# A change to a kernel

A Trainium2 kernel in Tile for eight cores. Each change is traced through the code before it is run; then its result is given, and at the end why.

## The inputs

From the reference program:

~~~python
D_MODEL = 1024
BATCH = 1
SEQ = 1024
DEPTH = 2
N_A = DEPTH // 2
N_B = DEPTH - N_A
HEAD_DIM = 64
N_HEADS = D_MODEL // HEAD_DIM
N_META = 16
BLOCK = 128
PAD = BLOCK - N_META
D_DECAY_LORA = max(32, int(round(1.8 * D_MODEL ** 0.5 / 32)) * 32)
D_AAA_LORA = max(32, int(round(1.8 * D_MODEL ** 0.5 / 32)) * 32)
D_MV_LORA = max(32, int(round(1.3 * D_MODEL ** 0.5 / 32)) * 32)
D_GATE_LORA = max(32, int(round(0.6 * D_MODEL ** 0.8 / 32)) * 32)
D_FF = int(math.ceil(8 * D_MODEL / 3 / 256)) * 256
CONV_WIDTH = 3
GN_EPS = 64e-5
RMS_EPS = 1e-6
kernel_name = "yoco_rwkv7_stickbreaking_hybrid"
~~~

The reference program's inputs, by name, type and shape, before any split over the cores:

~~~text
x: bfloat16 [1, 1024, 1024]
meta_tokens: bfloat16 [16, 1024]
norm_mix_g: bfloat16 [2, 1024]
norm_ffn_g: bfloat16 [2, 1024]
ffn_up: bfloat16 [2, 1024, 5632]
ffn_conv_w: bfloat16 [2, 3, 5632]
ffn_conv_b: bfloat16 [2, 5632]
ffn_down: bfloat16 [2, 2816, 1024]
rw_mix: bfloat16 [1, 6, 1024]
rw_wr: bfloat16 [1, 1024, 1024]
rw_wk: bfloat16 [1, 1024, 1024]
rw_wv: bfloat16 [1, 1024, 1024]
rw_wo: bfloat16 [1, 1024, 1024]
rw_w0: bfloat16 [1, 1024]
rw_w1: bfloat16 [1, 1024, 64]
rw_w2: bfloat16 [1, 64, 1024]
rw_a0: bfloat16 [1, 1024]
rw_a1: bfloat16 [1, 1024, 64]
rw_a2: bfloat16 [1, 64, 1024]
rw_g1: bfloat16 [1, 1024, 160]
rw_g2: bfloat16 [1, 160, 1024]
rw_kk: bfloat16 [1, 1024]
rw_ka: bfloat16 [1, 1024]
rw_rk: bfloat16 [1, 16, 64]
rw_lnx_g: bfloat16 [1, 1024]
rw_lnx_b: bfloat16 [1, 1024]
rw_v0: bfloat16 [0, 1024]
rw_v1: bfloat16 [0, 1024, 32]
rw_v2: bfloat16 [0, 32, 1024]
kv_norm_g: bfloat16 [1024]
sb_wk: bfloat16 [1024, 1024]
sb_wv: bfloat16 [1024, 1024]
sb_wq: bfloat16 [1, 1024, 1024]
sb_wo: bfloat16 [1, 1024, 1024]
final_norm_g: bfloat16 [1024]
~~~

## The kernel

This version passes the check below. Parts that the changes do not touch are left out, as marked.

~~~python
from contextlib import ExitStack
import numpy as np
import concourse.bass as bass
from concourse import mybir
from concourse.kernels.custom_comms.mesh import tile_mesh_alltoall_device
from concourse.libnrt import PhysicalAddress, get_dma_mask_from_physical, logical_to_physical_core_id
AF = mybir.ActivationFunctionType
OP = mybir.AluOpType
BF = mybir.dt.bfloat16
HF = mybir.dt.float16
F32 = mybir.dt.float32
G8 = [list(range(8))]
L, D, NM, T, NC_ = 1040, 1024, 16, 130, 8
E0 = T + 4
E1 = T + 2
FF, F2 = 2816, 5632
C = 64
NCH = 17
LP = NCH * C
NPAIR = 9
LN2 = float(np.log(2.0))
GN_EPS, RMS_EPS = 64e-5, 1e-6
def input_shard_spec():
    ax = ("core_a", "core_b", "hbm")
    return {
        "rw_kk": (None, ax),
        "rw_ka": (None, ax),
        "rw_rk": (None, ax, None),
        "rw_lnx_g": (None, ax),
        "rw_lnx_b": (None, ax),
    }
# ... lines 32 to 50 left out
def kernel(tc, ins, outs):
    nc = tc.nc
    V, A, P, PE = nc.vector, nc.scalar, nc.gpsimd, nc.tensor
# ... lines 54 to 56 left out
    def evac(out, in_):
        flip[0] ^= 1
        if flip[0]:
            A.copy(out, in_)
        else:
            V.tensor_copy(out, in_)
# ... lines 63 to 66 left out
    with cpool as cp, wpool as wp:
        def slab_rows(w2d, k0, n=4, gate=None, gate_fn=None):
            t = wp.tile([128, 4, 1024], BF, name="slab", tag="slab")
            if gate is not None:
                (gate_fn or P.tensor_copy)(t[0:1, 0, 0:1], gate)
            nc.sync.dma_start(out=t[:, 0:n, :], in_=w2d[k0 * 128:(k0 + n) * 128, :].rearrange("(k p) n -> p k n", p=128))
            return t
        def slab_cols(w2d, c0, gate=None):
            t = wp.tile([128, 8, 512], BF, name="slabc", tag="slab")
            if gate is not None:
                P.tensor_copy(t[0:1, 0, 0:1], gate)
            nc.sync.dma_start(out=t[:], in_=w2d[:, c0:c0 + 512].rearrange("(k p) n -> p k n", p=128))
            return t
        def two(w2d, gate=None, gate_fn=None):
            return [slab_rows(w2d, 0, gate=gate, gate_fn=gate_fn), slab_rows(w2d, 4)]
        def ksl(slabs, kt, m):
            return slabs[kt // 4][:, kt % 4, m * 128:(m + 1) * 128]
        cst = cp.tile([128, cnp.shape[1]], HF, name="cst")
        A.dma_start(out=cst[:, 0:128], in_=cdram[:, 0:128])
        A.preload_act_table_set("natural_log_exp_and_others")
        def cc(name):
            o, n = coff[name]
            return cst[:, o:o + n]
        ident = cc("ident")
        identb = cp.tile([128, 128], BF, name="identb")
        V.tensor_copy(identb[:], ident)
        ones = cp.tile([128, 128], BF, name="ones")
        V.memset(ones[:], 1.0)
        mb = cp.tile([128, E0], BF, name="mb")
        V.memset(mb[:], 1.0)
        V.memset(mb[:, 0:2], 0.0)
        epsr = cp.tile([128, 1], F32, name="epsr")
        V.memset(epsr[:], RMS_EPS)
        epsg = cp.tile([128, 1], F32, name="epsg")
        V.memset(epsg[:], GN_EPS)
        bkk = cp.tile([128, 1], F32, name="bkk")
        V.memset(bkk[:], 10.0 * LN2)
        H = cp.tile([128, 8, E0], F32, name="H")
        VT = cp.tile([128, 112], F32, name="VT")
        CV = [cp.tile([128, 4, 44], F32, name=f"CV{i}") for i in range(2)]
        YG = cp.tile([128, 4 + LP], HF, name="YG")
# ... lines 108 to 111 left out
        for nme in "kvrg":
            rcv[nme] = rp.tile([128, LP], HF, name=f"r_{nme}")
            P.memset(rcv[nme][:, L:LP], 0.0)
        rwa = rp.tile([128, 2, LP], HF, name="r_wa")
# ... lines 116 to 118 left out
        AR = p1.tile([128, 2, LP], BF, name="AR")
        ARc = AR[:].rearrange("p a (c s) -> p a c s", s=C)
        PP = p1.tile([128, NCH, C + 1], F32, name="PP")
        aF = p1.tile([128, NCH, C], HF, name="aF")
        bt = p1.tile([128, NCH, C], BF, name="bt")
        kt = p1.tile([128, NCH, C], BF, name="kt")
        bh = p1.tile([128, NCH, C], HF, name="bh")
        kh = p1.tile([128, NCH, C], HF, name="kh")
        bvb = p1.tile([128, LP], HF, name="bvb")
        SS = p1.tile([128, NCH + 1, C], HF, name="SS")
# ... lines 129 to 133 left out
        ET = mybir.EngineType
        with tc.sbuf_pool(name="p0", bufs=1) as sp, tc.psum_pool(name="q0", bufs=8) as pp, tc.manual_schedule(engines={ET.PE, ET.Activation, ET.DVE, ET.SP}):
            def bank(dt=F32):
                return pp.tile([128, 512 if dt is F32 else 1024], dt, name="bk", tag="bk")
            xa = sp.tile([128, 1024], BF, name="xa")
            xm = sp.tile([22, 1024], BF, name="xm")
            offx = nc.s_assert_within(pid * T - 20 * s1, 0, 890, skip_runtime_bounds_check_because="core 0 starts at 0, core 7 at 890")
            xin = ins["x"][0]
            vA = sp.tile([64, 128], BF, name="vA")
            vB = p1.tile([32, 128], BF, name="vB")
            vC = sp.tile([5, 128], BF, name="vC")
# ... lines 145 to 149 left out
            w1t = sp.tile([128, 8, 64], BF, name="w1t")
            a1t = sp.tile([128, 8, 64], BF, name="a1t")
            g1t = sp.tile([128, 8, 160], BF, name="g1t")
            w2t = sp.tile([65, 1024], BF, name="w2t")
            a2t = sp.tile([65, 1024], BF, name="a2t")
# ... lines 155 to 160 left out
            def vec(t, nm, r0, n):
                nc.sync.dma_start(out=t[r0:r0 + n, :], in_=ins[nm][:].flatten().rearrange("(r p) -> r p", p=128))
# ... lines 163 to 175 left out
            vt = sp.tile([128, 64], F32, name="vt")
            vtb = sp.tile([128, 64], BF, name="vtb")
# ... lines 178 to 180 left out
            sq = sp.tile([128, 1024], BF, name="sq")
            ss = sp.tile([128, 2], F32, name="ss")
            V.memset(ss[:], 1.0)
            A.activation(sq[:], xa[:], AF.Square, accum_out=ss[:, 0:1])
            nm_ = sp.tile([22, 1024], HF, name="nm_")
            V.scalar_tensor_tensor(nm_[:], xm[:], 1.0, xm[:], OP.mult, OP.mult, accum_out=ss[0:22, 1:2])
            rs = sp.tile([128, 2], F32, name="rs")
            A.activation(rs[:], ss[:], AF.Ln, scale=1.0 / D, bias=epsr[:])
            A.activation(rs[:], rs[:], AF.Exp, scale=-0.5)
            na = sp.tile([128, 1024], HF, name="na")
            V.tensor_scalar(na[:], xa[:], rs[:, 0:1], None, OP.mult)
            V.tensor_scalar(nm_[:], xm[:], rs[0:22, 1:2], None, OP.mult)
            def vb(i, n, k=8):
                return vtb[:, i:i + k].unsqueeze(2).to_broadcast([128, k, n])
            xpn = sp.tile([128, 8, 154], HF, name="xpn")
# ... lines 196 to 212 left out
            xpr = sp.tile([128, 8, 154], BF, name="xpr")
# ... lines 214 to 225 left out
            ng = sp.tile([128, 8, T], HF, name="ng")
            dx = sp.tile([128, 8, T], HF, name="dx")
            V.tensor_copy(ng[:], xpn[:, :, bass.ds(off + 4, T)])
            V.tensor_tensor(dx[:], xpn[:, :, bass.ds(off + 3, T)], ng[:], OP.subtract)
            def mix_tile():
                return sp.tile([128, 8, T], HF, name="mx", tag="mx", bufs=4)
            def mixed_v(i):
                m = mix_tile()
                for k in range(8):
                    V.scalar_tensor_tensor(m[:, k, :], dx[:, k, :], vt[:, 16 + 8 * i + k:17 + 8 * i + k], ng[:, k, :], OP.mult, OP.add)
                return m
            def mixed_a(i):
                m = mix_tile()
                for k in range(8):
                    A.activation(m[:, k, :], dx[:, k, :], AF.Copy, scale=vt[:, 16 + 8 * i + k:17 + 8 * i + k])
                V.tensor_tensor(m[:], m[:], ng[:], OP.add)
                return m
            def mixed_p(i):
                m = mix_tile()
                P.tensor_tensor(m[:], dx[:], vb(16 + 8 * i, T), OP.mult)
                P.tensor_tensor(m[:], m[:], ng[:], OP.add)
                return m
            sndt = [wp.tile([128, 4096], HF, name="slabh", tag="slab") for _ in range(2)]
# ... lines 249 to 253 left out
            def a2a(nme):
                tile_mesh_alltoall_device(tc, by8(rcv[nme]), snd[nme], replica_groups=G8)
# ... lines 256 to 264 left out
            tw = sp.tile([65, T], HF, name="tw")
            ta = sp.tile([65, T], HF, name="ta")
# ... lines 267 to 271 left out
            for ia, (nme, w2, tt, sc) in enumerate((("w", w2t, tw, -0.5 * float(np.exp(-0.5))), ("a", a2t, ta, -0.5))):
                tmp = sp.tile([128, 8, T], F32, name="tmp", bufs=2)
# ... lines 274 to 282 left out
            def proj(dst, slabs, src, g0=0, g1=3):
                for g in range(g0, g1):
                    m0, n = 3 * g, min(3, 8 - 3 * g)
                    b = bank()
                    for j in range(n):
                        for k in range(8):
                            PE.matmul(b[:, j * T:(j + 1) * T], ksl(slabs, k, m0 + j), src[:, k, :], start=(k == 0), stop=(k == 7))
                    A.copy(dst[:, m0:m0 + n, :], b[:, 0:n * T].rearrange("p (m t) -> p m t", m=n))
# ... lines 291 to 303 left out
            gs = wp.tile([128, 4096], BF, name="slabg", tag="slab")
            g2a, g2b = gs[:, 0:1024], gs[0:32, 1024:2048]
            cvr = gs[0:88, 2048:2560].rearrange("p (l a t) -> p l a t", l=2, a=2)
            tg1 = p1.tile([128, T], HF, name="tg1")
            tg2 = p1.tile([32, T], HF, name="tg2")
# ... lines 309 to 328 left out
            cum = wp.tile([128, 2048], F32, name="slabf", tag="slab")[:, 0:LP]
            Pinv = wp.tile([128, 2048], F32, name="slabf", tag="slab")[:, 0:LP].rearrange("p (c s) -> p c s", s=C)
            rn = wp.tile([128, 2048], F32, name="slabf", tag="slab")[:, 0:LP]
            hb = wp.tile([128, 4096], HF, name="slabh", tag="slab")
# ... lines 333 to 339 left out
            k2 = wp.tile([128, 4096], HF, name="slabh", tag="slab")[:, 0:LP].rearrange("p (c s) -> p c s", s=C)
            k2f = k2.rearrange("p c s -> p (c s)")
            kam = sp.tile([128, 2], F32, name="kam")
# ... lines 343 to 355 left out
            def keys1(lo, hi):
                V.scalar_tensor_tensor(kknf[:, lo:hi], rcv["k"][:, lo:hi], kkv, rn[:, lo:hi], OP.mult, OP.mult)
                hl = min(hi, L)
                V.tensor_tensor(nbf[:, lo:hl], kknf[:, lo:hl], rwa[:, 1, lo:hl], OP.mult)
            def keys2(lo, hi):
                c0, c1 = lo // C, hi // C
                V.tensor_tensor(aF[:, c0:c1], kkn[:, c0:c1], PP[:, c0:c1, 0:C], OP.mult)
                A.copy(ARc[:, 0, c0:c1], aF[:, c0:c1])
                V.tensor_tensor(bt[:, c0:c1], nb[:, c0:c1], Pinv[:, c0:c1], OP.mult)
                V.tensor_tensor(kt[:, c0:c1], k2[:, c0:c1], Pinv[:, c0:c1], OP.mult)
            def keys3(lo, hi):
                c0, c1 = lo // C, hi // C
                V.tensor_tensor(ARc[:, 1, c0:c1], rv["r"][:, c0:c1], PP[:, c0:c1, 1:C + 1], OP.mult)
            def keys4(lo, hi):
                c0, c1 = lo // C, hi // C
                V.tensor_tensor(bh[:, c0:c1], nb[:, c0:c1], Ph[:, c0:c1], OP.mult)
                V.tensor_tensor(kh[:, c0:c1], k2[:, c0:c1], Ph[:, c0:c1], OP.mult)
# ... lines 373 to 386 left out
            brk = p1.tile([128, 128], HF, name="brk")
            mones = p1.tile([128, 128], HF, name="mones")
            cen = p1.tile([128, 128], HF, name="cen")
            gl = p1.tile([128, LP], HF, name="gl")
            bog = p1.tile([128, LP], HF, name="bog")
# ... lines 392 to 394 left out
            def gate():
                for g in range(3):
                    m0, n = 3 * g, min(3, 8 - 3 * g)
                    b = b1()
                    for j in range(n):
                        PE.matmul(b[:, j * T:(j + 1) * T], g2a[:, (m0 + j) * 128:(m0 + j + 1) * 128], tg1[:], start=True, stop=False)
                        PE.matmul(b[:, j * T:(j + 1) * T], g2b[:, (m0 + j) * 128:(m0 + j + 1) * 128], tg2[:], start=False, stop=True)
                    A.copy(snd["g"][:, m0:m0 + n, :], b[:, 0:n * T].rearrange("p (m t) -> p m t", m=n))
                    yield
                a2a("g")
                wo0.extend(two(ins["rw_wo"][0], rcv["g"][0:1, 0:1]))
                yield
# ... lines 407 to 429 left out
        with ExitStack():
# ... lines 431 to 433 left out
            with tc.sbuf_pool(name="p1b", bufs=5) as st, tc.psum_pool(name="q1b", bufs=8) as pp:
                def b1(dt=F32):
                    return pp.tile([128, 512 if dt is F32 else 1024], dt, name="b1", tag="b1")
                load = {"A": 0.0, "V": 0.0}
                def ev(out, in_, cols):
                    ca, cv = load["A"] + cols * 0.83 + 60, load["V"] + cols * 1.04 + 65
                    if ca <= cv:
                        load["A"] = ca
                        A.copy(out, in_)
                    else:
                        load["V"] = cv
                        V.tensor_copy(out, in_)
                def mm(out, l, r, start=False):
                    PE.matmul(out, l, r, start=start, stop=True, skip_group_check=True)
                hsl = [slice(64 * h, 64 * h + 64) for h in range(2)]
                def scan_chunk(c, QG):
                    j = c % 2
                    b = b1()
                    for h in range(2):
                        mm(b[hsl[h], 0:64], ident[hsl[h], hsl[h]], QG[hsl[h], j, 2, :], True)
                    for h in range(2):
                        mm(b[hsl[h], 0:64], QG[hsl[h], j, 0, :], SS[hsl[h], c, :])
                    V.scalar_tensor_tensor(SS[:, c + 1, :], SS[:, c, :], PP[:, c, C:C + 1], b[:, 0:64], OP.mult, OP.add)
                    load["V"] += 200
                fin = ((0, 512), (512, 384), (896, 192))
                def bonus(g):
                    o, n = fin[g]
                    bb = b1()
                    PE.matmul(bb[:, 0:n], brk[:], bvb[:, o:o + n], start=True, stop=True)
                    bo = st.tile([128, 512], HF, name="bo", bufs=1)
                    V.tensor_tensor(bo[:, 0:n], bb[:, 0:n], rcv["v"][:, o:o + n], OP.mult)
                    V.scalar_tensor_tensor(bog[:, o:o + n], bo[:, 0:n], lbv, rcv["g"][:, o:o + n], OP.add, OP.mult)
                    load["V"] += 2 * n
                    yield
                def finish(g, y):
# ... lines 469 to 471 left out
                    y2 = st.tile([128, 512], BF, name="y2", bufs=2)
                    A.activation(y2[:, 0:n], yc[:, 0:n], AF.Square)
                    yg = st.tile([128, 512], HF, name="yg", bufs=2)
# ... lines 475 to 478 left out
                    rs2 = st.tile([128, 512], F32, name="rs2", bufs=2)
                    A.activation(rs2[:, 0:n], va[:, 0:n], AF.Ln, bias=epsg[:])
                    rs3 = st.tile([128, 512], HF, name="rs3", bufs=2)
# ... lines 482 to 486 left out
                def pair(p):
# ... lines 488 to 491 left out
                    MK = st.tile([128, 2, 5, 64], HF, name="MK", bufs=9)
# ... lines 493 to 506 left out
                    def np_tile():
                        b = b1()
                        return b[:, 0:384].rearrange("p (h a t) -> p h a t", h=2, a=3), st.tile([128, 2, 3, 64], HF, name="NP", bufs=14)
# ... lines 510 to 520 left out
                    for it in range(1, 5):
# ... lines 522 to 533 left out
                        if it == 3:
                            TM = st.tile([128, 2, 4, 64], HF, name="TM", bufs=6)
# ... lines 536 to 545 left out
                    TX = st.tile([128, 2, 2, 64], HF, name="TX", bufs=6)
                    UW = st.tile([128, 2, 128], HF, name="UW", bufs=6)
                    QG = st.tile([128, 2, 4, 64], HF, name="QG", bufs=8)
# ... lines 549 to 565 left out
                    for i in range(6):
                        if nch == 1 and i in (0, 2, 3):
                            continue
                        for d in range(2):
                            for c in range(nch):
                                hs, rs_ = hsl[c ^ d], hsl[c]
                                U, W = UW[rs_, d, 0:64], UW[rs_, d, 64:128]
                                TMi = lambda a: TM[rs_, d, a, :]
                                l, r, o = ((W, TMi(2), 0), (W, MK[rs_, d, 1, :], 1), (TMi(2), U, 2), (TMi(3), TMi(0), 2), (U, MK[rs_, d, 1, :], 3), (TMi(0), MK[rs_, d, 3, :], 3))[i]
                                mm(bc[c][hs, 64 * o:64 * o + 64], l, r, i == 0 or (nch == 1 and i == 1))
                    for c in range(nch):
                        if nch == 2:
                            ev(QG[:, c].rearrange("p a t -> p (a t)"), bc[c][:, 0:256], 256)
                        else:
                            for o in (1, 3):
                                ev(QG[:, c, o, :], bc[c][:, 64 * o:64 * o + 64], 64)
                    yield
                    ready[p] = post(p, n, nch, QG)
                    qgs[p] = QG
                def scan():
                    for c in range(NCH - 1):
                        while c // 2 not in qgs:
                            yield
                        scan_chunk(c, qgs[c // 2])
                        scanned[0] = c + 1
                        yield
                def post(p, n, nch, QG):
                    yield
                    g = 0 if p < 4 else 1 if p < 7 else 2
                    if ys[g] is None:
                        ys[g] = st.tile([128, 512], HF, name="ysb", bufs=3)
                    b = b1()
                    o = (p - (0, 4, 7)[g]) * 128
                    for j in range(nch):
                        tt = slice(128 * p + 64 * j, 128 * p + 64 * j + 64)
                        for h in range(2):
                            mm(b[hsl[h], 64 * j:64 * j + 64], SS[hsl[h], 2 * p + j, :], QG[hsl[h], j, 1, :], j == 0)
                        for h in range(2):
                            mm(b[hsl[h], 64 * j:64 * j + 64], SS[hsl[h], 2 * p + j, :], AR[hsl[h], 1, tt])
                    V.tensor_tensor(ys[g][:, o:o + n].rearrange("p (a t) -> p a t", t=64), b[:, 0:n].rearrange("p (a t) -> p a t", t=64), QG[:, 0:nch, 3, :], OP.add)
                    load["V"] += 200
                    if p in (3, 6, 8):
                        yield
                        yield from finish(g, ys[g])
                ready, qgs, scanned = {}, {}, [0]
                order = list(range(NPAIR))
                scn = scan()
                live, tick, done, tail = [], 0, 0, []
                while live or order or done < NPAIR or tail:
                    if order:
                        live.append(pair(order.pop(0)))
                    if tick == 0:
                        live.append(prep())
                        live.append(gate())
                    if tick in (11, 13, 15):
                        live.append(bonus((tick - 11) // 2))
                    tick += 1
                    gens = list(live)
                    half = (len(gens) + 1) // 2
                    for part in (gens[:half], gens[half:]):
                        next(scn, None)
                        for gen in part:
                            if next(gen, "end") == "end":
                                live.remove(gen)
                    if done in ready and scanned[0] >= min(2 * done + 2, NCH - 1):
                        tail.append(ready.pop(done))
                        done += 1
                    for gen in list(tail):
                        if next(gen, "end") == "end":
                            tail.remove(gen)
        p1stack.close()
        rstack.close()
        def a2a_tokens(sp, bank, src_ap, ne, name):
            wb = bank()
            for _ in range(9):
                PE.matmul(wb[:, 0:3 * ne], ones[:], src_ap[:, 0:3, :], start=True, stop=True)
            r = sp.tile([128, 8, ne], HF, name="rcv" + name)
            tile_mesh_alltoall_device(tc, r[:], src_ap, replica_groups=G8)
            return r
        def windows(buf, start, ne):
            a = buf[:, start:start + ne].unsqueeze(1).to_broadcast([128, 8, ne])
            return bass.AP(a.tensor, a.offset, [a.ap[0], [T, 8], [1, ne]])
        def add_proj(sp, bank, slabs, src, hv, ne):
            for g in range(3):
                m0, n = 3 * g, min(3, 8 - 3 * g)
                b = bank()
                for j in range(n):
                    for k in range(8):
                        PE.matmul(b[:, j * ne:(j + 1) * ne], ksl(slabs, k, m0 + j), src[:, k, :], start=(k == 0), stop=(k == 7))
                V.tensor_tensor(hv[:, m0:m0 + n, :], hv[:, m0:m0 + n, :], b[:, 0:n * ne].rearrange("p (m t) -> p m t", m=n), OP.add)
        def rstd(sp, bank, hv, ne, warm=0, keep=None, inv=None):
            b = bank()
            sq = sp.tile([128, 8, E0], BF, name="sqn")
            for k0, k1 in ((0, 3), (3, 6), (6, 8)):
                A.activation(sq[:, k0:k1, 0:ne], hv[:, k0:k1, :], AF.Square)
                for k in range(k0, k1):
                    PE.matmul(b[:, 0:ne], ones[:], sq[:, k, 0:ne], start=(k == 0), stop=(k == 7))
            wb = bank() if warm else None
            for _ in range(warm):
                PE.matmul(wb[:, 0:3 * ne], ones[:], sq[:, 0:3, 0:ne], start=True, stop=True)
            r = keep if keep is not None else sp.tile([128, E0], F32, name="rstd")
            lg = inv if inv is not None else r
            A.activation(lg[:, 0:ne], b[:, 0:ne], AF.Ln, scale=1.0 / D, bias=epsr[:])
            A.activation(r[:, 0:ne], lg[:, 0:ne], AF.Exp, scale=-0.5)
            if inv is not None:
                A.activation(inv[:, 0:ne], lg[:, 0:ne], AF.Exp, scale=0.5)
            return r
        def prescaled(sp, hv, gi, ne, name):
            t = sp.tile([128, 8, ne], F32, name=name)
            for k in range(8):
                V.tensor_scalar(t[:, k, :], hv[:, k, :], VT[:, gi + k:gi + k + 1], None, OP.mult)
            return t
        def normed(out, hg, r, ne):
            for k in (0, 2, 4, 6):
                V.tensor_tensor(out[:, k:k + 2, :], hg[:, k:k + 2, :], r[:, 0:ne].unsqueeze(1).to_broadcast([128, 2, ne]), OP.mult)
        fw = {}
        def ffn_loads(lay, n0=0, n1=17, gate=None):
            up, dn = ins["ffn_up"][lay], ins["ffn_down"][lay]
            cb, dsl = fw.setdefault(lay, ({}, {}))
            for n, i in list(enumerate((0, 5, 6, "d0", 1, 7, "d1", 2, 8, "d2", 3, 9, "d3", 4, 10, "d4", "d5")))[n0:n1]:
                gt = gate if n < 10 else None
                if isinstance(i, int):
                    cb[i] = slab_cols(up, 512 * i, gt)
                else:
                    j = int(i[1])
                    dsl[j] = slab_rows(dn, 4 * j, min(4, 22 - 4 * j), gate=gt)
        def ffn(lay, hv, ne, mask, extra=None, idle=None):
            no = ne - 2
            if lay == 0:
                ffn_loads(0)
            cb, dsl = fw[lay]
            if extra is not None:
                extra()
            with tc.sbuf_pool(name="ff", bufs=1) as sp, tc.psum_pool(name="fq", bufs=5) as pp, tc.manual_schedule(engines={mybir.EngineType.Activation, mybir.EngineType.Pool}):
                def bank():
                    return pp.tile([128, 512], F32, name="bk", tag="bk")
                hg = prescaled(sp, hv, 16 + 8 * lay, ne, "hg")
                hb = sp.tile([128, 8, ne], BF, name="hb")
                for k0, k1 in ((0, 3), (3, 6), (6, 8)):
                    P.tensor_copy(hb[:, k0:k1, :], hg[:, k0:k1, :])
                pre = {}
                early = (0, 22, 1, 23)
                for m in early:
                    pre[m] = bank()
                r = rstd(sp, bank, hv, ne, 0, *((rlast, rinv) if lay == 0 else ()))
                for k in range(8):
                    for m in early:
                        PE.matmul(pre[m][:, 0:ne], cb[m // 4][:, k, (m % 4) * 128:(m % 4) * 128 + 128], hb[:, k, :], start=(k == 0), stop=(k == 7))
                A.preload_act_table_set("silu_and_others")
                if mask is not None:
                    V.tensor_tensor(r[:, 0:ne], r[:, 0:ne], mask, OP.mult)
                hn = sp.tile([128, 8, ne], HF, name="hn")
                normed(hn, hg, r, ne)
                act = sp.tile([128, 22, no], HF, name="act")
                acc = [pp.tile([128, 512], F32, name=f"acc{i}", bufs=1) for i in range(3)]
                w = CV[lay]
                def conv(m):
                    if m in pre:
                        b = sp.tile([128, ne], F32, name=f"u{m}")
                        V.tensor_tensor(b[:], pre[m][:, 0:ne], r[:, 0:ne], OP.mult)
                    else:
                        b = bank()
                    for k in range(0 if m not in pre else 8, 8):
                        PE.matmul(b[:, 0:ne], cb[m // 4][:, k, (m % 4) * 128:(m % 4) * 128 + 128], hn[:, k, :], start=(k == 0), stop=(k == 7))
                    t = sp.tile([128, no], F32, name="cv", bufs=8)
                    A.activation(t[:], b[:, 2:ne], AF.Identity, scale=w[:, 2, m:m + 1], bias=w[:, 3, m:m + 1])
                    V.scalar_tensor_tensor(t[:], b[:, 1:ne - 1], w[:, 1, m:m + 1], t[:], OP.mult, OP.add)
                    V.scalar_tensor_tensor(t[:], b[:, 0:no], w[:, 0, m:m + 1], t[:], OP.mult, OP.add)
                    return t
                def gated(i, tg, tv):
                    sg = sp.tile([128, no], F32, name="sg", bufs=4)
                    A.activation(sg[:], tg[:], AF.Silu)
                    V.tensor_tensor(act[:, i, :], sg[:], tv[:], OP.mult)
                def down(i):
                    for m in range(8):
                        PE.matmul(acc[m // 3][:, (m % 3) * no:(m % 3) * no + no], dsl[i // 4][:, i % 4, m * 128:(m + 1) * 128], act[:, i, :], start=(i == 0 and m % 3 == 0), stop=(i == 21), skip_group_check=True)
                hist = []
                for i in range(22):
                    if i == 4 and idle is not None:
                        idle()
                    tg = conv(i)
                    tv = conv(22 + i)
                    hist.append((i, tg, tv))
                    if i >= 1:
                        gated(*hist[i - 1])
                    if i >= 3:
                        down(i - 3)
                gated(*hist[21])
                A.preload_act_table_set("natural_log_exp_and_others")
                for i in range(19, 22):
                    down(i)
                ho = hv[:, :, 2:ne]
                for g in range(3):
                    n = min(3, 8 - 3 * g)
                    V.tensor_tensor(ho[:, 3 * g:3 * g + n, :], ho[:, 3 * g:3 * g + n, :], acc[g][:, 0:n * no].rearrange("p (m t) -> p m t", m=n), OP.add)
            return ho
        with tc.sbuf_pool(name="w0", bufs=1) as sp, tc.psum_pool(name="w0q", bufs=4) as pp:
            bank = lambda: pp.tile([128, 512], F32, name="bk", tag="bk")
            yr = a2a_tokens(sp, bank, windows(YG, 0, E0), E0, "y")
            add_proj(sp, bank, wo0, yr, H, E0)
        rstack = ExitStack()
        rp = rstack.enter_context(tc.sbuf_pool(name="rcv1", bufs=1))
        rkq = rp.tile([128, 2, L], HF, name="r1_kq")
        rcv = {"v": rp.tile([128, L], HF, name="r1_v"), "k": rkq[:, 0, :], "q": rkq[:, 1, :]}
        OG = rp.tile([128, 2 + L], HF, name="OG")
        V.memset(OG[:, 0:2], 0.0)
        rlast = rp.tile([128, E0], F32, name="rlast")
        rinv = rp.tile([128, E0], F32, name="rinv")
        skq = rp.tile([128, 2, 8, T], HF, name="skq")
        s1v = rp.tile([128, 8, T], HF, name="s1v")
        wstack = ExitStack()
        wp2 = wstack.enter_context(tc.sbuf_pool(name="wpool2", bufs=1))
        wsb = {}
        def load_qkv():
            for n, w in (("k", ins["sb_wk"]), ("q", ins["sb_wq"][0]), ("v", ins["sb_wv"])):
                wsb[n] = []
                for i in range(2):
                    t = wp2.tile([128, 4, 1024], BF, name=f"w2_{n}{i}")
                    P.tensor_copy(t[0:1, 0, 0:1], H[0:1, 7, 0:1])
                    nc.sync.dma_start(out=t[:], in_=w[i * 512:(i + 1) * 512, :].rearrange("(k p) n -> p k n", p=128))
                    wsb[n].append(t)
        h2 = ffn(0, H, E0, None, load_qkv)
        wo1 = two(ins["sb_wo"][0])
        with tc.sbuf_pool(name="qk", bufs=1) as sp, tc.psum_pool(name="qkp", bufs=7) as pp, tc.manual_schedule(engines={mybir.EngineType.Activation}):
            bank = lambda: pp.tile([128, 512], F32, name="bk", tag="bk")
            ho = h2[:, :, 2:E1]
            xkv = sp.tile([128, 8, T], HF, name="xkv")
            xq = sp.tile([128, 8, T], HF, name="xq")
            for x, gi in ((xkv, 32), (xq, 8)):
                for k in range(8):
                    V.scalar_tensor_tensor(x[:, k, :], ho[:, k, :], VT[:, gi + k:gi + k + 1], rlast[:, 4:4 + T], OP.mult, OP.mult)
            r = rstd(sp, bank, ho, T)
            A.preload_act_table_set("softplus")
            rr = sp.tile([128, T], F32, name="rr")
            V.tensor_tensor(rr[:], r[:, 0:T], rinv[:, 4:4 + T], OP.mult)
            for nme, src in (("k", xkv), ("q", xq), ("v", xkv)):
                dst = s1v if nme == "v" else skq[:, "kq".index(nme)]
                gs = [(3 * g, min(3, 8 - 3 * g)) for g in range(3)]
                bs = [bank() for _ in gs]
                todo = [(k, g) for k in range(8) for g in range(3)] if nme == "k" else [(k, g) for g in range(3) for k in range(8)]
                for k, g in todo:
                    m0, n = gs[g]
                    for j in range(n):
                        PE.matmul(bs[g][:, j * T:(j + 1) * T], ksl(wsb[nme], k, m0 + j), src[:, k, :], start=(k == 0 and j == 0), stop=(k == 7), skip_group_check=True)
                for (m0, n), b in zip(gs, bs):
                    bv = b[:, 0:n * T].rearrange("p (m t) -> p m t", m=n)
                    V.scalar_tensor_tensor(dst[:, m0:m0 + n, :], bv, 0.125 if nme == "q" else 1.0, rr[:].unsqueeze(1).to_broadcast([128, n, T]), OP.mult, OP.mult)
                if nme == "q":
                    tile_mesh_alltoall_device(tc, rkq[:].rearrange("p a (r t) -> p a r t", r=8), skq[:], "R P a S F -> S P a R F", replica_groups=G8)
                elif nme == "v":
                    tile_mesh_alltoall_device(tc, rcv["v"][:].rearrange("p (r t) -> p r t", r=8), dst[:], replica_groups=G8)
        wstack.close()
        ffn_loads(1, 0, 3, rcv["v"][0:1, 0:1])
        groups = [(0, 384), (384, 384), (768, 256)]
        hsl = [slice(64 * h, 64 * h + 64) for h in range(2)]
        nkb = 9
        tail0 = 1024
        tn = L - tail0
        lead = {g: (q0 + qn - 1) // 128 for g, (q0, qn) in enumerate(groups)}
        def mm(out, l, r, start=False):
            PE.matmul(out, l, r, start=start, stop=True, skip_group_check=True)
        with tc.sbuf_pool(name="at", bufs=1) as sp, tc.manual_schedule(engines={mybir.EngineType.Activation, mybir.EngineType.PE, mybir.EngineType.DVE, mybir.EngineType.Pool}):
            vtok = sp.tile([128, 9, 128], HF, name="vtok")
            units = {}
            zer = sp.tile([128, 512], HF, name="zer")
            V.memset(zer[:], 0.0)
            with tc.psum_pool(name="atp", bufs=3) as pp:
                ssum = sp.tile([128, 2, nkb - 1, tn], HF, name="ssum")
                tails = {}
                Dv, es, ex = {}, {}, {}
                def prefix(g, kb):
                    q0, qn = groups[g]
                    qs, n, ls, sb_ = units[g, kb]
                    first = kb == lead[g]
                    for h in range(2):
                        mm(Dv[g][:, h, qs - q0:qn], cc("nst"), sb_[:, h, :], first and (h == 0 or g < 2))
                def exponent(g, kb):
                    q0, qn = groups[g]
                    qs, n, ls, sb_ = units[g, kb]
                    es[g, kb] = e = sp.tile([128, 2, 384], F32, name="e", bufs=6)
                    V.tensor_tensor(e[:, :, 0:n], Dv[g][:, :, qs - q0:qn], ls, OP.subtract)
                def advance(g, kb):
                    q0, qn = groups[g]
                    qs, n, ls, sb_ = units[g, kb]
                    if kb > 0:
                        for h in range(2):
                            mm(Dv[g][:, h, qs - q0:qn], cc("nstc"), sb_[:, h, :])
                        prefix(g, kb - 1)
                def weights(g, kb):
                    n = units[g, kb][1]
                    ex[g, kb] = wt = sp.tile([128, 2, 384], HF, name="wt", bufs=4)
                    A.activation(wt[:, :, 0:n], es.pop((g, kb))[:, :, 0:n], AF.Exp)
                def unit(i, parts):
                    z = pp.tile([128, 2, 512], F32, name="z2")
                    off, cols = 0, []
                    for part in parts:
                        if part == "tail":
                            for h in range(2):
                                mm(z[:, h, off + 8 * tn:off + nkb * tn], zer[:, 0:128], zer[:, 0:tn], True)
                            for kb in range(nkb):
                                kn = min(128, L - 128 * kb)
                                for h in range(2):
                                    mm(z[0:kn, h, off + kb * tn:off + (kb + 1) * tn], rcv["k"][hsl[h], 128 * kb:128 * kb + kn], rcv["q"][hsl[h], tail0:L], kb == 0)
                            for h in range(2):
                                mm(z[0:tn, h, off + 8 * tn:off + nkb * tn], ident[0:tn, 0:tn], cc("nbg")[0:tn, 0:tn])
                            n = nkb * tn
                        else:
                            g, kb = part
                            q0, qn = groups[g]
                            qs = max(q0, 128 * kb)
                            n = q0 + qn - qs
                            for h in range(2):
                                mm(z[:, h, off:off + n], rcv["k"][hsl[h], 128 * kb:128 * kb + 128], rcv["q"][hsl[h], qs:qs + n], True)
                            if 128 * kb >= q0:
                                for h in range(2):
                                    mm(z[:, h, off:off + 128], ident, cc("nbg"))
                        cols.append((part, off, n))
                        off += n
                    ls = sp.tile([128, 2, off], HF, name=f"ls{i}")
                    sb_ = sp.tile([128, 2, off], HF, name=f"sb{i}")
                    s32 = sp.tile([128, 2, 512], F32, name="s32", bufs=4)
                    A.activation(s32[:, :, 0:off], z[:, :, 0:off], AF.Softplus)
                    V.tensor_tensor(ls[:], s32[:, :, 0:off], z[:, :, 0:off], OP.subtract)
                    P.tensor_copy(sb_[:], s32[:, :, 0:off])
                    for part, o, n in cols:
                        if part == "tail":
                            tails["ls"], tails["sb"] = ls[:, :, o:o + n], sb_[:, :, o:o + n].rearrange("p h (k t) -> p h k t", t=tn)
                        else:
                            g, kb = part
                            units[part] = (max(groups[g][0], 128 * kb), n, ls[:, :, o:o + n], sb_[:, :, o:o + n])
                def vt(b, g):
                    ks = range(8 * g, min(9, 8 * g + 8))
                    for k in ks:
                        n = min(128, L - 128 * k)
                        PE.transpose(b[0:n, (k % 8) * 128:(k % 8) * 128 + 128], rcv["v"][:, 128 * k:128 * k + n], ident)
                    n = 128 if g == 0 else 16
                    A.copy(vtok[0:n, ks[0]:ks[-1] + 1, :], b[0:n, 0:128 * len(ks)].rearrange("p (k c) -> p k c", c=128))
                order = [[(2, 6), (2, 5)], [(1, 3)], [(2, 7), (1, 5), "tail"], [(2, 4), (2, 3)], [(1, 4), (2, 2)], [(1, 2)], [(0, 2), (0, 1)], [(1, 1)], [(2, 1), (2, 0)], [(1, 0)], [(0, 0)]]
                ld = 3
                for i, parts in enumerate(order):
                    unit(i, parts)
                    if i == 0:
                        vb_ = [pp.tile([128, 1024], HF, name=f"vb{g}", bufs=1) for g in range(2)]
                        idle = vb_[1]
                    if i == 3:
                        vt(vb_[0], 0)
                        vt(vb_[1], 1)
                        wm = pp.tile([128, 512], F32, name="vb1", bufs=1)
                        Dv[2] = pp.tile([128, 2, 256], F32, name="vb0", bufs=1)
                    if i == 4:
                        prefix(2, 7)
                    if i in (7, 9):
                        advance(2, 7 if i == 7 else 6)
                    if i in (5, 7, 9):
                        exponent(2, 7 - (i - 5) // 2)
                    if i > 4:
                        for _ in range(1 if i < 10 else 5):
                            mm(wm[:], zer[:, 0:128], zer[:], True)
                    for _ in range(2):
                        if i > 0 and ld < 8:
                            ffn_loads(1, ld, ld + 1, rcv["v"][0:1, 0:1])
                            ld += 1
                sv, lst = tails["sb"], tails["ls"]
                P.memset(ssum[:, :, nkb - 2, :], 0.0)
                P.tensor_copy(ssum[0:tn, :, nkb - 2, :], sv[0:tn, :, nkb - 1, :])
                for kb in range(nkb - 3, -1, -1):
                    P.tensor_tensor(ssum[:, :, kb, :], ssum[:, :, kb + 1, :], sv[:, :, kb + 1, :], OP.add)
                A.preload_act_table_set("natural_log_exp_and_others")
                Dv[1] = pp.tile([128, 2, 512], F32, name="z2")
                Dv[0] = pp.tile([128, 2, 512], F32, name="z2")
                O2 = pp.tile([128, 2, 512], F32, name="z2")
                OO = [O2[:, 0, :], O2[:, 1, :]]
                DT = pp.tile([128, 512], F32, name="vb1", bufs=1)
                begun = set()
                def output(g, kb):
                    q0, qn = groups[g]
                    qs, n, ls, sb_ = units[g, kb]
                    c0 = qs - q0
                    wt = ex.pop((g, kb))
                    if g < 2:
                        for h in range(2):
                            mm(OO[g][hsl[h], c0:qn], vtok[:, kb, hsl[h]], wt[:, h, 0:n], (g, h) not in begun)
                            begun.add((g, h))
                    else:
                        for i in range(c0 // 128, 2):
                            for h in range(2):
                                mm(OO[i][hsl[h], 384:512], vtok[:, kb, hsl[h]], wt[:, h, 128 * i - c0:128 * i - c0 + 128], (i, h) not in begun)
                                begun.add((i, h))
                def tail1():
                    dv = DT[:, 0:2 * nkb * tn].rearrange("p (h k t) -> p h k t", h=2, t=tn)
                    mm(dv[:, :, 0:nkb - 1, :], cc("nst"), sv[:, :, 0:nkb - 1, :], True)
                    mm(dv[:, :, nkb - 1, :], cc("nst")[0:tn, :], sv[0:tn, :, nkb - 1, :])
                    mm(dv[:, :, 0:nkb - 1, :], cc("neg"), ssum[:])
                def tail15():
                    et = sp.tile([128, 2, nkb * tn], F32, name="et")
                    V.tensor_tensor(et[:], DT[:, 0:2 * nkb * tn].rearrange("p (h k) -> p h k", h=2), lst, OP.subtract)
                    wtt = sp.tile([128, 2, nkb, tn], HF, name="wtt")
                    A.activation(wtt[:], et[:].rearrange("p h (k t) -> p h k t", t=tn), AF.Exp)
                    return wtt
                def tail2(wtt):
                    o = DT[:, 320:320 + 2 * tn].rearrange("p (h t) -> p h t", h=2)
                    for kb in range(nkb):
                        kn = min(128, L - 128 * kb)
                        mm(o, vtok[0:kn, kb, :], wtt[0:kn, :, kb, :])
                    for h in range(2):
                        A.copy(OG[hsl[h], 2 + tail0:2 + L], o[hsl[h], h, :])
                early = [(2, 7), (2, 6), (2, 5)]
                seq = [(1, 5), (2, 4), (1, 4), (2, 3), (1, 3), (2, 2), (0, 2), (1, 2), (2, 1), (0, 1), (1, 1), "t", (2, 0), (1, 0), (0, 0)]
                advance(2, 5)
                prefix(1, lead[1])
                for st in early:
                    weights(*st)
                late = list(early)
                for st in seq:
                    if st == (1, 3):
                        prefix(0, lead[0])
                    if st == (1, 2):
                        tail1()
                    if st == "t":
                        wtt = tail15()
                    else:
                        exponent(*st)
                        advance(*st)
                        weights(*st)
                        late.append(st)
                    for _ in range(2 if len(late) > 2 else 1):
                        if len(late) > 1:
                            output(*late.pop(0))
                for st in late:
                    output(*st)
                tail2(wtt)
                q1, n1 = groups[1]
                V.tensor_copy(OG[:, 2 + q1:2 + q1 + n1], OO[1][:, 0:n1])
                A.copy(OG[:, 2:2 + n1], OO[0][:, 0:n1])
                q2 = groups[2][0]
                for i in range(2):
                    (V.tensor_copy if i else A.copy)(OG[:, 2 + q2 + 128 * i:130 + q2 + 128 * i], OO[i][:, 384:512])
        with tc.sbuf_pool(name="w1", bufs=1) as sp, tc.psum_pool(name="w1q", bufs=4) as pp:
            bank = lambda: pp.tile([128, 512], F32, name="bk", tag="bk")
            orr = a2a_tokens(sp, bank, windows(OG, 0, E1), E1, "o")
            ffn_loads(1, 8, 17, orr[0:1, 0, 0:1])
            add_proj(sp, bank, wo1, orr, h2, E1)
        rstack.close()
        mb1 = cp.tile([128, E1], BF, name="mb1")
        V.tensor_copy(mb1[:], mb[:, bass.ds(2 * s1, E1)])
        gpc = tc.sbuf_pool(name="gather", bufs=1)
        gp = gpc.__enter__()
        ga = [gp.tile([65, 8, 2, 256], BF, name=f"ga{i}") for i in range(4)]
        h4 = ffn(1, h2, E1, mb1[:], idle=lambda: [P.memset(t[:], 0.0) for t in ga])
        with tc.sbuf_pool(name="fin", bufs=1) as sp, tc.psum_pool(name="finq", bufs=6) as pp:
            bank = lambda dt=F32: pp.tile([128, 512 if dt is F32 else 1024], dt, name="bk", tag="bk")
            gh = sp.tile([128, 8, T], BF, name="gh")
            for k in range(8):
                V.tensor_scalar(gh[:, k, :], h4[:, k, :], VT[:, 40 + k:41 + k], None, OP.mult)
            bt = [bank(BF) for _ in range(4)]
            sq = sp.tile([128, 8, T], BF, name="sqf")
            rb = bank()
            for k0, k1 in ((0, 3), (3, 6), (6, 8)):
                A.activation(sq[:, k0:k1, :], h4[:, k0:k1, :], AF.Square)
                for k in range(k0, k1):
                    for t in range(2):
                        PE.matmul(rb[0:65, t:t + 1], sq[:, k, 65 * t:65 * t + 65], ones[:, 0:1], start=(k == 0 and t == 0), stop=(k == 7), skip_group_check=True)
            for k in range(8):
                for t in range(2):
                    PE.transpose(bt[k // 2][0:65, t * 256 + (k % 2) * 128:t * 256 + (k % 2) * 128 + 128], gh[:, k, 65 * t:65 * t + 65], identb[:])
            rt = sp.tile([65, 2], F32, name="rt")
            A.activation(rt[:], rb[0:65, 0:2], AF.Ln, scale=1.0 / D, bias=epsr[0:65])
            A.activation(rt[:], rt[:], AF.Exp, scale=-0.5)
            om = [sp.tile([65, 2, 256], BF, name=f"om{i}") for i in range(4)]
            for i in range(4):
                bv = bt[i][0:65, 0:512].rearrange("p (a f) -> p a f", a=2)
                if i % 2:
                    for a in range(2):
                        A.activation(om[i][:, a, :], bv[:, a, :], AF.Identity, scale=rt[:, a:a + 1])
                else:
                    V.tensor_tensor(om[i][:], bv, rt[:].unsqueeze(2).to_broadcast([65, 2, 256]), OP.mult)
            with tc.collective(replica_groups=G8, shared_outs=[t[:] for t in ga], sems=4) as col:
                for arm in tc.SwitchCoreId([mybir.EngineType.Pool]):
                    me = arm.logical % 8
                    phys = [logical_to_physical_core_id(arm.logical - me + i, arm.node_id_4) for i in range(8)]
                    if me:
                        dst = PhysicalAddress.from_phys(phys[0], node_id=arm.node_id_4)
                        for i in range(4):
                            col.remote_dma(ga[i][:, me], om[i][:], remote_sem=col.sems[i], pid=dst.pnc, routing_id=dst.rid, dma_engine_mask=get_dma_mask_from_physical(phys[me], phys[0]))
                    else:
                        col.wait_entry_barrier(synchronizes=[t[:] for t in ga])
                        for i in range(4):
                            col.wait_inc(col.sems[i], sum(bin(get_dma_mask_from_physical(q, phys[0])).count("1") for q in phys[1:]), acquire=[ga[i][:]])
            out = outs[0][0]
            for i in range(4):
                fs = slice(256 * i, 256 * i + 256)
                q = nc.sync if i % 2 else A
                q.dma_start(out=out[0:49, fs], in_=om[i][16:65, 0, :])
                q.dma_start(out=out[49:114, fs], in_=om[i][:, 1, :])
            for i in range(4):
                fs = slice(256 * i, 256 * i + 256)
                for q, r0, r1 in ((A, 1, 4), (nc.sync, 4, 8)):
                    q.dma_start(out=out[130 * r0 - 16:130 * r1 - 16, fs].rearrange("(a p) f -> p a f", p=65), in_=ga[i][:, r0:r1].rearrange("p r a f -> p (r a) f"))
        gpc.__exit__(None, None, None)
~~~

## The check

Each version is built for the chip and then run in the instruction-level simulator with its race detector on. The run must end, and the outputs must be finite and agree with the reference within bounds. A version can fail by a data race, a semaphore race, a deadlock, NaN or inf, wrong values, a read of memory that it has not written, or a refusal by the build. The simulator fills memory that was never written with NaN and refuses most reads of bytes that still belong to an earlier tile. Tile gives a tile its slot at its first write; tiles of one tag take their slots in the order in which the code first writes them, while other ready work may be reordered; a deadlock over slots is found when the kernel is built.

## Change 1, to the kernel above

~~~diff
--- before.py
+++ after.py
@@ -763,6 +763,8 @@
             bank = lambda: pp.tile([128, 512], F32, name="bk", tag="bk")
             yr = a2a_tokens(sp, bank, windows(YG, 0, E0), E0, "y")
             add_proj(sp, bank, wo0, yr, H, E0)
+        _d=nc.dram_tensor('dbg_H1',[128, 8, 134],F32,kind='Internal')
+        nc.gpsimd.dma_start(out=_d[:],in_=H[:])
         rstack = ExitStack()
         rp = rstack.enter_context(tc.sbuf_pool(name="rcv1", bufs=1))
         rkq = rp.tile([128, 2, L], HF, name="r1_kq")
@@ -786,6 +788,8 @@
                     wsb[n].append(t)
         h2 = ffn(0, H, E0, None, load_qkv)
         wo1 = two(ins["sb_wo"][0])
+        _d=nc.dram_tensor('dbg_H2',[128, 8, 132],F32,kind='Internal')
+        nc.gpsimd.dma_start(out=_d[:],in_=h2)
         with tc.sbuf_pool(name="qk", bufs=1) as sp, tc.psum_pool(name="qkp", bufs=7) as pp, tc.manual_schedule(engines={mybir.EngineType.Activation}):
             bank = lambda: pp.tile([128, 512], F32, name="bk", tag="bk")
             ho = h2[:, :, 2:E1]
@@ -970,14 +974,14 @@
                     for h in range(2):
                         A.copy(OG[hsl[h], 2 + tail0:2 + L], o[hsl[h], h, :])
                 early = [(2, 7), (2, 6), (2, 5)]
-                seq = [(1, 5), (2, 4), (1, 4), (2, 3), (1, 3), (2, 2), (0, 2), (1, 2), (2, 1), (0, 1), (1, 1), "t", (2, 0), (1, 0), (0, 0)]
+                seq = [(1, 5), (2, 4), (1, 4), (0, 2), (1, 3), (2, 3), (0, 1), (1, 2), (2, 2), (0, 0), (1, 1), (2, 1), (1, 0), "t", (2, 0)]
                 advance(2, 5)
                 prefix(1, lead[1])
                 for st in early:
                     weights(*st)
                 late = list(early)
                 for st in seq:
-                    if st == (1, 3):
+                    if st == (1, 4):
                         prefix(0, lead[0])
                     if st == (1, 2):
                         tail1()
@@ -1000,12 +1004,16 @@
                 q2 = groups[2][0]
                 for i in range(2):
                     (V.tensor_copy if i else A.copy)(OG[:, 2 + q2 + 128 * i:130 + q2 + 128 * i], OO[i][:, 384:512])
+        _d=nc.dram_tensor('dbg_OG',[128, 1040],BF,kind='Internal')
+        nc.gpsimd.dma_start(out=_d[:],in_=OG[:,2:2+L])
         with tc.sbuf_pool(name="w1", bufs=1) as sp, tc.psum_pool(name="w1q", bufs=4) as pp:
             bank = lambda: pp.tile([128, 512], F32, name="bk", tag="bk")
             orr = a2a_tokens(sp, bank, windows(OG, 0, E1), E1, "o")
             ffn_loads(1, 8, 17, orr[0:1, 0, 0:1])
             add_proj(sp, bank, wo1, orr, h2, E1)
         rstack.close()
+        _d=nc.dram_tensor('dbg_H3',[128, 8, 132],F32,kind='Internal')
+        nc.gpsimd.dma_start(out=_d[:],in_=h2)
         mb1 = cp.tile([128, E1], BF, name="mb1")
         V.tensor_copy(mb1[:], mb[:, bass.ds(2 * s1, E1)])
         gpc = tc.sbuf_pool(name="gather", bufs=1)
~~~

### Trace

1. Hunks in order.
   - Hunk 1: DRAM tensor `dbg_H1` [128, 8, 134] F32 and a gpsimd DMA from `H[:]`.
   - Hunk 2: `dbg_H2` [128, 8, 132] F32, gpsimd DMA from `h2`.
   - Hunk 3: a new `seq`; `prefix(0, lead[0])` moves from trip (1,3) to trip (1,4). It touches `Dv[0..2]`, `O2`, `DT`, and the tags `e` (6), `wt` (4) and `z2` (3).
   - Hunk 4: `dbg_OG` [128, 1040] BF from `OG[:,2:2+L]`, which is HF.
   - Hunk 5: `dbg_H3` from `h2`.

2. Are the DMA operands legal? `H` is [128, 8, E0=134] F32, matching `dbg_H1`. `h2` is `hv[:, :, 2:ne]` with ne=134, so 132 columns match `dbg_H2` and `dbg_H3`. OG contributes 1040 columns, but fp16 goes to bf16, which is a cast. The Trainium skill's DMA page ties a cast during DMA to GpSimd's software path, and `nc.gpsimd` issues it. Sources are SBUF and partitions sit in dim 0. The largest strided case is 128×8=1024 runs of 528 bytes, about 64 per engine, with little descriptor scratch. No operand is refused.

3. Are the dumped bytes written and ordered? `add_proj` reads and rewrites every `H[:, m0:m0+n, :]` for m=0..7 before hunk 1. The ffn's last loop adds into columns 2:134 before hunk 2, and the second `add_proj` adds into `h2` before hunk 5. OG gets 0:384 and 384:768, two blocks of 128 from 768, and 1024:1040 from `tail2`: all 1040 columns. Later writes of H and the release of OG by `rstack.close()` follow tile accesses, which Tile orders against these reads. Each `_d` has its own name, one writer and no reader.

4. Does the new `seq` keep every unit once? Group 0: 2,1,0. Group 1: 5,4,3,2,1,0. Group 2: 4,3,2,1,0 after the early 7,6,5. That is 14 units plus "t", each group descending. `advance(g, kb)` issues `prefix(g, kb-1)`, so the next `exponent` in that group finds its prefix.

5. Does (0,2) read `Dv[0]` before it is written? `lead[0]` = 383//128 = 2. (0,2) is now trip 4, and `if st == (1, 4): prefix(0, lead[0])` runs in trip 3. It writes columns 256:384 in both banks with start set. Had the old trigger stayed, trip 4 would have preceded it; the moved condition closes this.

6. Do the `z2` slots still turn over? First writes: `prefix(1,5)` takes `Dv[1]`; trip 1's output (2,7) takes `O2`; trip 3's prefix takes `Dv[0]`. Previously `Dv[0]` came at trip 5, also after O2. The slots are those of units 8, 9 and 10, whose readers `A.activation(s32...)` and the subtract stand earlier in code. No wait points forward.

7. `wt` with 4 slots: early fills 3 and trip 1 fills the fourth. Late is then 4 and two outputs leave 2. Trip 2 raises it to 3 and two outputs leave 1; its fifth `wt` waits only on the issued output (2,7). Afterwards each unit makes 2 and one output leaves 1. At "t" late is 1 and nothing pops. The last unit (2,0) makes 2, outputs (1,0), and the final loop outputs (2,0). `e` is consumed in the same trip by `weights`, so 6 slots suffice.

8. Do accumulation flags depend on the changed order? (2,7) starts bank OO[1] in columns 384:512; (2,6) starts OO[0]. Both are in `early`, output in trip 1, before any other output. `begun` then blocks every further start. Trip 5 outputs (0,2) into OO[0] 256:384, whose bits are clear, so it overwrites; (0,1) overwrites 128:256 and adds to the rest. The PSUM page's bank-clearing rule gives the same sums. In `Dv[0]` the one start per bank precedes `prefix(0,1)`, which overwrites 128:256 and adds on 256:384.

9. Is the tail disturbed? `tail1()` runs at (1,2), the eighth trip as before, and "t" comes six trips later. `tail1` starts DT's bank at columns 0:288; `tail2` uses 320:352 with bits clear and runs after the loop. `wtt` is bound at "t". The order holds.

10. Could PE writes meet DVE reads in one bank? `exponent` reads `Dv[g]`, and `advance` then writes the same tile; Tile serializes same-bank accesses of two engines. The final OG copies read O2 after the last `output`, again on one tile.

11. Could the added Pool DMAs block a cycle? Each waits only on producers earlier in the code. Lines of the library all-to-all are unseen, but nothing earlier waits on a dump.

12. The riskiest new access is trip 4's `exponent(0, 2)` read of `Dv[0]`, closed by the moved `if st == (1, 4)`. The dumps leave the result alone and the reorder keeps each chain. A pass is expected.

Verdict before the run: it passes the check (chance of passing: 90 in 100).

### Result

The version passed the check.

## Why change 1 passed

A near version read memory that it had not written, or went out of bounds:

~~~text
concourse.bass_interp.WorkerFailure: Worker process crashed during simulation: 1 (exit code 1), 2 (exit code 1), 3 (exit code 1), 4 (exit code 1), 5 (exit code 1), 6 (exit code 1), 7 (exit code 1), 8 (exit code 1)
Worker 1 raised RuntimeError: Attempt to read data for psum tensor z2_3927 (id: 263) accessed memory that's potentially conflicting with
- z2_3900 (line 863, id: 261)
(The other workers' errors are in this exception's `raised`, and on stderr.)
~~~

From that version to this one:

~~~diff
--- before.py
+++ after.py
@@ -982,5 +982,5 @@
                 late = list(early)
                 for st in seq:
-                    if st == (1, 3):
+                    if st == (1, 4):
                         prefix(0, lead[0])
                     if st == (1, 2):
~~~

The weakest place is the read of `Dv[0]` in `exponent(0, 2)`. In the new `seq`, (0, 2) is the fourth entry and (1, 3) the fifth. Nothing seeds `Dv[0]` except `prefix(0, lead[0])`, with `lead[0]` = 383 // 128 = 2, so it must run before `exponent(0, 2)` in the fourth trip. `if st == (1, 4):` fires in the third and writes columns 256:384 of both halves with start set. Each later unit of group 0 is fed by `advance`, which ends in `prefix(g, kb - 1)`.

The near version differs in that condition alone. It kept `(1, 3)`, so the fourth trip's `V.tensor_tensor(e[:, :, 0:n], Dv[g][:, :, qs - q0:qn], ls, OP.subtract)` read the tile one trip before its seed. The message reports a read of one `z2` PSUM tensor that conflicts with another, made at line 863. Counted back from the second diff's header, line 863 is `z = pp.tile([128, 2, 512], F32, name="z2")` in `unit`. The tile read is `Dv[0]`: `Dv[1]` and `O2`, the other `z2` tiles of this stage, are written before they are read. The original kernel was safe with `(1, 3)` because (0, 2) stood seventh.

The rule comes from the code and the check: a PSUM tile must be written before its first read, since a slot's bytes belong to the earlier tile until then. The dumps only read fully written tiles into DRAM tensors that nothing reads.

The trace in hindsight. The forecast was right. Step 5 decided it: it put the seed in trip 3 and the first read in trip 4, and said what the old trigger would have done, which the near run bears out. The recount agrees: 14 units plus "t", (1, 2) eighth in both orders, "t" six trips after it, late going 4 to 2 then 3 to 1, and (0, 2) output in trip 5. The result settles, for the build and simulator, the doubts over slot turnover, the casting OG dump and the DMAs on Pool. Step 11 left the library all-to-all lines unseen, and step 6 took the slot mapping to the last three units as given. No chip run was made.

To carry over. When a sequence of units is reordered and an accumulator is seeded by a trigger keyed to one named entry, check that the trigger still fires before the first entry that reads that accumulator.
